# A change to a kernel

A Trainium2 kernel in raw Bass for eight cores. Each change is traced through the code before it is run; then its result is given, and at the end why.

## The inputs

From the reference program:

~~~python
D_MODEL = 1024
BATCH = 1
SEQ = 2048
DEPTH = 1
MIX_WIDTH = D_MODEL
CONV_WIDTH = MIX_WIDTH // 2
SSM_WIDTH = MIX_WIDTH - CONV_WIDTH
CONV_KERNEL = 31
SSM_GROUP = 16
SSM_GROUPS = SSM_WIDTH // SSM_GROUP
SSM_STATE = 64
IN_COLS = 2 * CONV_WIDTH + SSM_WIDTH
FFN_HIDDEN = ((8 * D_MODEL + 3 * 256 - 1) // (3 * 256)) * 256
DT_MIN = 1e-3
DT_MAX = 1e-1
NORM_EPS = 1e-6
kernel_name = "hybrid_conformer_s5_parallel_encoder"
_drawn_inputs = setup_inputs
def setup_inputs(seed: int = 0) -> dict:
    key = jax.random.key(seed)
    ks = jax.random.split(key, 24)
    f32 = jnp.float32
    L2 = (DEPTH, 2)
    def nrm(k, shape, scale):
        return jax.random.normal(k, shape, f32) * scale
    def gain(k, shape):
        return 1.0 + 0.05 * jax.random.normal(k, shape, f32)
    n_idx = jnp.arange(SSM_STATE, dtype=f32)
    a_im_base = jnp.broadcast_to(math.pi * n_idx, L2 + (SSM_GROUPS, SSM_STATE))
    return {
        "x": jax.random.normal(ks[0], (BATCH, SEQ, D_MODEL), f32),
        "mix_norm_pre": gain(ks[1], (DEPTH, D_MODEL)),
        "mix_norm_post": gain(ks[2], (DEPTH, D_MODEL)),
        "w_in": nrm(ks[3], (DEPTH, D_MODEL, IN_COLS), D_MODEL ** -0.5),
        "conv_dw_w": nrm(ks[4], (DEPTH, CONV_KERNEL, CONV_WIDTH), CONV_KERNEL ** -0.5),
        "conv_dw_b": nrm(ks[5], (DEPTH, CONV_WIDTH), 0.02),
        "conv_ln_g": gain(ks[6], (DEPTH, CONV_WIDTH)),
        "conv_ln_b": nrm(ks[7], (DEPTH, CONV_WIDTH), 0.02),
        "ssm_a_re": -0.5 + 0.01 * jax.random.normal(ks[8], L2 + (SSM_GROUPS, SSM_STATE), f32),
        "ssm_a_im": a_im_base + 0.01 * jax.random.normal(ks[9], L2 + (SSM_GROUPS, SSM_STATE), f32),
        "ssm_log_dt": jax.random.uniform(ks[10], L2 + (SSM_GROUPS,), f32, math.log(DT_MIN), math.log(DT_MAX)),
        "ssm_b_re": nrm(ks[11], L2 + (SSM_GROUPS, SSM_STATE, SSM_GROUP), (2 * SSM_GROUP) ** -0.5),
        "ssm_b_im": nrm(ks[12], L2 + (SSM_GROUPS, SSM_STATE, SSM_GROUP), (2 * SSM_GROUP) ** -0.5),
        "ssm_c_re": nrm(ks[13], L2 + (SSM_GROUPS, SSM_GROUP, SSM_STATE), (2 * SSM_STATE) ** -0.5),
        "ssm_c_im": nrm(ks[14], L2 + (SSM_GROUPS, SSM_GROUP, SSM_STATE), (2 * SSM_STATE) ** -0.5),
        "ssm_d": nrm(ks[15], (DEPTH, SSM_WIDTH), 1.0),
        "ssm_glu_w": nrm(ks[16], (DEPTH, SSM_WIDTH, SSM_WIDTH), SSM_WIDTH ** -0.5),
        "ssm_glu_b": nrm(ks[17], (DEPTH, SSM_WIDTH), 0.02),
        "w_out": nrm(ks[18], (DEPTH, MIX_WIDTH, D_MODEL), MIX_WIDTH ** -0.5),
        "ffn_norm_pre": gain(ks[19], (DEPTH, D_MODEL)),
        "ffn_norm_post": gain(ks[20], (DEPTH, D_MODEL)),
        "ffn_w_gate": nrm(ks[21], (DEPTH, D_MODEL, FFN_HIDDEN), D_MODEL ** -0.5),
        "ffn_w_up": nrm(ks[22], (DEPTH, D_MODEL, FFN_HIDDEN), D_MODEL ** -0.5),
        "ffn_w_down": nrm(ks[23], (DEPTH, FFN_HIDDEN, D_MODEL), FFN_HIDDEN ** -0.5),
    }
def setup_inputs(seed=0):
    import zlib
    import numpy as np
    out = dict(_drawn_inputs(seed))
    spreads = {}
    factors = {'conv_ln_b': 4.017,
     'ssm_a_re': 200.0,
     'ssm_glu_b': 8.0,
     'ssm_a_im': 34.608,
     'ssm_log_dt': 37.296,
     'ssm_b_re': 48.248,
     'ssm_b_im': 48.28,
     'ssm_c_re': 47.488,
     'ssm_c_im': 48.432}
    for name, (base, spread) in spreads.items():
        noise = np.random.default_rng([zlib.crc32(name.encode()), seed]).standard_normal(out[name].shape)
        drawn = base * np.exp(spread * noise) if base else spread * noise
        out[name] = __import__('jax').numpy.asarray(drawn.astype(out[name].dtype))
    for name, factor in factors.items():
        out[name] = (out[name] * factor).astype(out[name].dtype)
    return out
~~~

## The kernel

This version passes the check below. Parts that the changes do not touch are left out, as marked.

~~~python
import math
from contextlib import ExitStack
import concourse.bass as bass
from concourse import mybir
F32 = mybir.dt.float32
F32R = mybir.dt.float32r
I32 = mybir.dt.int32
ALU = mybir.AluOpType
ACT = mybir.ActivationFunctionType
P = 128
CORES = 8
EPS = 1e-6
MAGIC = 12582912.0
GROUPS, GROUP = 32, 16
CONV_TAPS = 31
CH = 8
GQ = 8
# ... lines 18 to 24 stand in the diff
SH, SPAN, SLOTS = 4, 284, 3
E_AT = (12, 15, 18, 21)
ROUND_AT = {22: 0, 23: 1, 24: 2, 25: 3, 26: 4, 28: 5, 30: 6}
ROWS_AT = (7, 8, 9, 11, 12, 13, 14, 15, 16, 18, 19, 21, 22, 23, 24, 25)
BC_AT = (9, 15, 23, 27)
WARM, WARM_X1 = 10, 9
HALF, HSIN, HABS, HCOS = 6, 7, 8, 18
SMALL = [("a_re", GROUPS), ("a_im", GROUPS), ("log_dt", GROUPS), ("mix_norm_pre", 8), ("ffn_norm_pre", 8),
         ("conv_ln_g", 4), ("conv_ln_b", 4), ("ssm_glu_b", 4), ("conv_dw_b", 4), ("carry_mask", CORES - 1),
         ("conv_dw_w", P)]
N_SMALL = sum(w for _, w in SMALL)
def hybrid_encoder(nc, t):
# ... lines 37 to 39 left out
    TOK, D = x_own.shape
    KD = D // P
# ... lines 42 to 44 left out
    G, H = GROUPS, GROUP
    NP_ = P // 2
    T = x_rows.shape[0]
    NC = T // CH
    OC = TOK // CH
    RC = NC - OC
    NSUP = RC // SUP
# ... lines 52 to 58 left out
    QUARTERS = G // GQ
    XPB = KD // 2
    STEPS = NBLK * KD
    BC = UB // CH
    PAIR = 2 * BC
    ROUNDS = NBLK // 2 * G // GR
    UNITS = ROUNDS // 2
    assert CH * H == P and 2 * NP_ == P and OC == SUP and NSUP == CORES - 1 and KD == 8 and NT == 2
    W_U, W_VG, W_GLU, W_OUT_C, W_OUT_S = 0, 4, 12, 14, 18
# ... lines 68 to 73 left out
        return nc.dram_tensor(name, shape, F32, kind="Internal").ap()
    u_d = scratch("u_scratch", [NBLK, G, H, CH, BC])
    t_d = scratch("t_scratch", [QUARTERS, H, 2 * CH, GQ * H])
    with ExitStack() as ctx:
        def sb(name, shape, dt=F32, scope=ctx):
            return scope.enter_context(nc.sbuf_tensor(name, shape, dt))
        def sem(name):
            return ctx.enter_context(nc.semaphore(name))
        def sems(name, n):
            return [sem(f"{name}{i}") for i in range(n)]
        def over(*layouts):
            made, sizes = [], []
            for layout in layouts:
                size = 0
                with ExitStack() as scope:
                    for name, shape, *dt in layout:
                        made.append(scope.enter_context(nc.sbuf_tensor(name, shape, *(dt or [F32]))))
                        size += -(-math.prod(shape[1:]) // 8) * 8
                sizes.append(size)
            sb("under_" + layouts[0][0][0], [P, max(sizes)])
            return made
# ... lines 95 to 101 left out
        at = 0
# ... lines 103 to 124 left out
        act_t = sb("act_t", [P, 2, TOK], F32, fscope)
        x1_diag = sb("x1_diag", [P, NT, P], F32, fscope)
        tmp = sb("tmp", [P, NT, D], F32, fscope)
        fscope.close()
        ef = sb("ef", [P, 2, G, P])
        f_sb, gg_odd, ccq = over([("f_sb", [P, 2, 2 * GQ, P])],
                                 [("gg_odd", [P, 2, GQ, H, CH]), ("ccq", [P, 2, G, 2, H])])
        dd, rstd_bc, rstd_diag, turned, lf, l0, taps, m_sb = over(
            [("dd", [H, G, H]), ("rstd_bc", [P, UB]), ("rstd_diag", [P, 4, P]), ("turned", [P, 2, P]),
             ("lf", [P, QUARTERS, 2, GQ, H]), ("l0", [H, QUARTERS, GQ, H])],
            [("taps", [P, CT, STRIDES * SH, LANES])],
            [("m_sb", [P, G, P])])
# ... lines 137 to 157 stand in the diff
            [("gg_even", [P, 2, GQ, H, CH]), ("bb", [P, 2, G, H]), ("pe", [P, 2, G, CH])],
            [("s_sb", [P, 2, 2, GQ, PAIR])],
            [("z_tok", [P, G // GR, P])])
        gg = lambda q: (gg_even, gg_odd)[q % 2]
        u_sb = sb("u_sb", [P, 2, GQ, PAIR])
        rows, x_cols, cin, cv, sig = over([("rows", [P, 2, D])], [("x_cols", [P, KD, CIN])],
                                          [("cin", [P, CT, CIN]), ("cv", [P, CT, TOK]), ("sig", [P, 2, CIN])])
        x_hi, x_lo, power_tmp, bi_t, _, u_st, t_hi, t_lo, cols, x_y = over(
            [("x_hi", [P, XR, UB], F32R), ("x_lo", [P, XR, UB], F32R),
             ("power_tmp", [P, 2, P]), ("bi_t", [P, 2, G, OC // RUN - 1]), ("beside_t", [P, 64]), ("u_st", [P, CT, UB])],
            [("t_hi", [P, KD, TOK], F32R), ("t_lo", [P, KD, TOK], F32R)],
            [("cols", [P, KD, CIN]), ("x_y", [P, 2, G, OC])])
# ... lines 170 to 194 left out
        def freed(n):
            kind, i = stream[n]
            step = 2 * i + 1
# ... lines 198 to 216 left out
        def weights_of_u_used(kk):
            step = STEPS - KD + 2 * kk + 1
            return x_used[step % XR], step // XR + 1
        def st_evacs(r, ri):
            early = min(r, ROUNDS // 2)
            return 8 * early + 4 * (r - early) + (ri + 1) * (4 if r < ROUNDS // 2 else 2)
        block = ctx.enter_context(nc.Block())
        @block.sync
        def _(sp):
            def store_u(b):
                for m in range(CT):
                    sp.wait_ge(s["u_evac"], CT * b + m + 1)
                    sp.dma_start(u_d[b, m * GQ:(m + 1) * GQ].rearrange("g h j c -> (g h) (j c)"), u_st[:, m, :])\
                        .then_inc(s["u_stored"], 16)
            def load_u(unit):
                pair, q = divmod(unit, QUARTERS)
                sp.wait_ge(s["u_stored"], 16 * CT * 2 * (pair + 1))
                if unit >= 2:
                    sp.wait_ge(s["st_ready"], 4 * (unit - 1))
                for half in range(2):
                    sp.dma_start(u_sb[:, unit % 2, :, half * BC:(half + 1) * BC],
# ... lines 238 to 243 stand in the diff
                sp.wait_ge(s["lf_done"], QUARTERS)
                for q in range(QUARTERS):
                    sp.dma_start(t_d[q, :, CH - 1:2 * CH - 1], lf[:, q, 1].rearrange("p g h -> p (g h)"))\
                        .then_inc(s["t_stored"], 16)
                sp.wait_ge(s["t_stored"], 16 * QUARTERS)
                for q in range(QUARTERS):
                    sp.dma_start(t_d[q, :, 0:CH], lf[:, q, 0].rearrange("p g h -> p (g h)"))\
                        .then_inc(s["t_placed"], 16)
            def store_lag0():
                sp.wait_ge(s["l_evac"], 1)
                sp.wait_ge(s["t_placed"], 16 * QUARTERS)
                for q in range(QUARTERS):
                    sp.dma_start(t_d[q, :, CH - 1], l0[:, q].rearrange("p g n -> p (g n)"))\
                        .then_inc(s["lag0_stored"], 16)
            def load_toeplitz(q):
                sp.wait_ge(s["lag0_stored"], 16 * QUARTERS)
                if q:
                    sp.wait_ge(s["m_laid"], q)
                else:
                    sp.wait_ge(s["own_normed"], KD)
# ... lines 264 to 266 left out
            def shift_columns(c):
                sp.wait_ge(s["c_done"], c + 1)
                if c >= SLOTS:
                    sp.wait_ge(s["conv_pe"], c - SLOTS + 1)
# ... lines 271 to 275 left out
            def load_residual():
                sp.wait_ge(s["scanned"], QUARTERS)
                for n in range(NT):
                    sp.dma_start(xb[:, n, :], x_own[n * P:(n + 1) * P, :]).then_inc(s["xb_landed"], 16)
                sp.wait_ge(s["xy_laid"], 2 * QUARTERS)
                for gain, n in ((gp_mix, "mix_norm_post"), (gp_ffn, "ffn_norm_post")):
                    sp.dma_start(gain[:], t[n][0].partition_broadcast(P)).then_inc(s["gp_in"], 16)
            load = lambda to, of: sp.dma_start(to, of).then_inc(s["consts_in"], 16)
            def load_w(kk):
                sp.dma_start(w_s[:, kk, :], w_units[W_U + kk]).then_inc(w_landed[kk], 16)
            def load_out_c(k):
                slot = out_slot(k)
                sp.wait_ge(*weights_of_u_used(slot))
                sp.dma_start(w_c[:, slot, :], w_units[W_OUT_C + k]).then_inc(c_landed[k], 16)
            def load_out_s(k):
                slot = out_slot(k)
                sp.wait_ge(s["conv_pe"], CT)
                sp.dma_start(w_s[:, slot, :], w_units[W_OUT_S + k]).then_inc(w_landed[slot], 16)
# ... lines 294 to 308 left out
            sp.dma_start(w_s[:, 0, 0:UB], w_units[W_U][:, 0:UB]).then_inc(s["w_first"], 16)
            sp.dma_start(raw[:, 0, 0:UB], x_units[0][:, 0:UB]).then_inc(s["x_first"], 16)
            sp.dma_start(w_s[:, 0, UB:D], w_units[W_U][:, UB:D]).then_inc(w_landed[0], 16)
            for n, (kind, i) in enumerate(stream):
                units = x_units if kind == "x" else w_units
                if n >= RAW:
                    sp.wait_ge(*freed(n - RAW))
                if n == 0:
                    sp.dma_start(raw[:, n, UB:D], units[i][:, UB:D]).then_inc(raw_landed[n], 16)
                else:
                    sp.dma_start(raw[:, n % RAW, :], units[i]).then_inc(raw_landed[n % RAW], 16)
                for piece in beside.get((kind, i), ()):
                    piece()
            for n in range(2 * NT):
                cols = slice(n % 2 * 512, (n % 2 + 1) * 512)
                sp.wait_ge(s["rows_added"], 2 * NT + n + 1)
                sp.dma_start(out[n // 2 * P:(n // 2 + 1) * P, cols], xb[:, n // 2, cols]).then_inc(s["out_stored"], 16)
            sp.wait_ge(s["out_stored"], 32 * NT)
        def gg_product(engine, q, o, n, c):
            qg = slice(GQ * q, GQ * q + GQ)
            shape = [P, GQ, H, CH]
            return engine.tensor_tensor(o, pe[:, n, qg, :].unsqueeze(2).broadcast_to(shape),
                                        bb[:, c, qg, :].unsqueeze(3).broadcast_to(shape), ALU.mult)
        whole = slice(0, P)
        def step(engine, link_, cur, prev, level, gs, o, b1, b2, shape):
            pr = qr_t[:, level:level + 1, gs]
            pi = qi_t[:, level, :, gs]
            if len(shape) == 4:
                pr, pi = pr.unsqueeze(3), pi.unsqueeze(3)
            link_(engine.tensor_tensor(b1, prev, pr.broadcast_to(shape), ALU.mult), False)
            link_(engine.tensor_tensor(b2, prev[:, ::-1], pi.broadcast_to(shape), ALU.mult))
# ... lines 340 to 375 stand in the diff
            engine.tensor_tensor(w_lo[:, i % RING, :], raw[:, n % RAW, :], w_hi[:, i % RING, :].bitcast(F32),
                                 ALU.subtract).then_inc(split_done[i % RING], 1)
        def f_part(engine, link_, q, part, scratch):
            qg = slice(GQ * q, GQ * q + GQ)
            shape = [P, GQ, H, CH]
            place_, g0 = f_at[q]
            pa = lambda n: pf[:, n, qg, :].unsqueeze(2).broadcast_to(shape)
            co = lambda n: cc[:, n, qg, :].unsqueeze(3).broadcast_to(shape)
            ri, k = divmod(part, 3)
            o = place_[:, ri, g0:g0 + GQ, :].rearrange("p g (h j) -> p g h j", j=CH)
            if k == 0:
                link_(engine.tensor_tensor(o, pa(0), co((0, 2)[ri]), ALU.mult))
            elif k == 1:
                link_(engine.tensor_tensor(scratch, pa(1), co((1, 0)[ri]), ALU.mult))
            else:
                link_(engine.tensor_tensor(o, o, scratch, ALU.subtract))
        @block.gpsimd
        def _(pool):
# ... lines 394 to 406 left out
            for half, d in ((slice(0, NP_), 0), (slice(NP_, P), 1)):
                pool.tensor_copy(ccq[half, 0, :, d], cc[half, 0]).then_inc(s["cq_ready"], 1)
                pool.tensor_copy(ccq[half, 1, :, d], cc[half, 2]).then_inc(s["cq_ready"], 1)
            pool.tensor_tensor(dd[:], dd[:], ident[0:H, 0:H].unsqueeze(1).broadcast_to([H, G, H]), ALU.mult)\
# ... lines 411 to 413 left out
                chained[0] += 1
                ins.then_inc(s["pool_chain"], 1)
                pool.wait_ge(s["pool_chain"], chained[0])
            def copy(o, a):
                chain(pool.tensor_copy(o, a))
            def negated(o, a):
# ... lines 420 to 427 stand in the diff
                chain(pool.tensor_tensor(out_re, p1, p2, ALU.subtract))
                product(p1, ar, bi)
                product(p2, ai, br)
                chain(pool.tensor_tensor(out_im, p1, p2, ALU.add))
            def powers_for_f():
# ... lines 433 to 483 stand in the diff
                    for parts, slots, at in ((fwd, slice(0, NSUP), 0), (bwd, slice(4, NSUP), 0), (bwd, slice(0, 4), 3)):
                        n = slots.stop - slots.start
                        of_sup = mask[parts, slots].unsqueeze(1).broadcast_to([NP_, G, n])
                        product(to[parts, :, at:at + n], of[parts, :, slots], of_sup)
                copy(ci_t[:, 1], ci_t[:, 0])
                negated(ci_t[:, 0], ci_t[:, 0])
# ... lines 490 to 498 stand in the diff
            pool.wait_ge(s["lane_ready"], 1)
            pool.wait_ge(s["lag0_stored"], 16 * QUARTERS)
            pool.wait_ge(s["u_evac"], CT * NBLK)
            shape = [P, STRIDES * SH, LANES]
            for c in range(CT):
                pool.tensor_tensor(taps[:, c], conv_w[:, c].unsqueeze(2).broadcast_to(shape),
                                   lane[:].unsqueeze(1).broadcast_to(shape), ALU.mult).then_inc(s["taps_laid"], 1)
            pool.wait_ge(s["mean_copied"], 1)
            for k in range(CT):
                pool.tensor_tensor(cv[:, k, :], cv[:, k, :], ln_mean, ALU.subtract).then_inc(s["dev_done"], 1)
# ... lines 509 to 518 left out
        def _(act):
            def scale_w(n):
# ... lines 521 to 525 left out
                act.activation(w_hi[:, i, cols], w_s[:, i, cols], ACT.Copy).then_inc(whi_done[i], 1)
            def split_hi(i):
# ... lines 528 to 530 left out
                act.activation(w_hi[:, i % RING, :], raw[:, n % RAW, :], ACT.Copy).then_inc(whi_done[i % RING], 1)
            def x_hi_step(n):
                at = place["x", n // 2]
                act.wait_ge(raw_landed[at % RAW], 16 * (at // RAW + 1))
# ... lines 535 to 552 left out
            def copy_bc(i):
# ... lines 554 to 556 left out
                act.activation(rstd_bc[:], ps[:, 4, :], ACT.Copy).then_inc(s["bc_copied"], 1)
            def evacuate_u(b, tiles=range(CT)):
                if b:
                    act.wait_ge(s["u_stored"], 16 * CT * b)
                for m in tiles:
                    if m < CT - 1:
                        act.wait_ge(s["u_ready"], (CT - 1) * b + m + 1)
                    else:
                        step = KD * b + KD - 1
                        act.wait_ge(x_used[step % XR], step // XR + 1)
                    act.activation(u_st[:, m, :], ps[:, m, :], ACT.Copy).then_inc(s["u_raw"], 1)
            def evacuate_e(q):
                for r in range(4):
                    act.wait_ge(s["et_ready"], 4 * q + r + 1)
                    g0 = GQ * q + 4 * (r % 2)
                    act.activation(ef[:, r // 2, g0:g0 + 4, :], ps[:, 6 + r % 2, :].rearrange("p (g n) -> p g n", g=4),
                                   ACT.Copy).then_inc(s["e_evac"], 1)
# ... lines 574 to 579 left out
            def lay_responses(q):
                act.wait_ge(s["lt_ready"], q + 1)
                act.activation(lf[:, q].rearrange("p f g h -> p g f h"),
                               ps[:, 5, 2 * P:4 * P].rearrange("p (g f h) -> p g f h", g=GQ, f=2), ACT.Copy)\
                    .then_inc(s["lf_done"], 1)
            def evacuate_states(r):
                unit = r // 2
                if r == 0:
                    act.wait_ge(s["l_ready"], QUARTERS)
                    act.wait_ge(s["et_ready"], 4 * QUARTERS)
                if unit >= 2:
                    act.wait_ge(s["folded"], unit - 1)
                gs = slice(GR * (r % 2), GR * (r % 2) + GR)
                g_own = slice(GR * r, GR * r + GR)
                first = OC if r < ROUNDS // 2 else 0
# ... lines 595 to 605 stand in the diff
                        act.activation(sw[NP_:P, ri, g_own, OC:0:-1], v[NP_:P, :, 0:OC], ACT.Copy)\
                            .then_inc(s["st_evac"], 1)
            def sines():
                act.wait_ge(s["angle_ready"], 1)
                act.activation(pv[:, HSIN], pv[:, HALF], ACT.Sin).then_inc(s["trig_ready"], 1)
                act.activation(pv[:, HABS], pv[:, HALF], ACT.Abs).then_inc(s["act_chain"], 1)
                act.wait_ge(s["act_chain"], 1)
                act.activation(pv[:, HCOS], pv[:, HABS], ACT.Sin, bias=halfpi[:, 0:1], scale=-1.0)\
# ... lines 614 to 657 left out
            def lay_m(q):
# ... lines 659 to 661 left out
                act.activation(m_sb[:, GQ * q:GQ * q + GQ, :].rearrange("p g (h j) -> p g h j", j=CH),
                               m_in[:].rearrange("p j (g h) -> p g h j", g=GQ), ACT.Copy).then_inc(s["m_laid"], 1)
# ... lines 664 to 667 left out
            def lay_xy(q):
                gs = slice(GQ * q, GQ * q + GQ)
                act.wait_ge(s["scanned"], q + 1)
                act.activation(x_y[0:NP_, :, gs, :], sw[0:NP_, :, gs, 0:OC], ACT.Copy).then_inc(s["xy_laid"], 1)
                act.activation(x_y[NP_:P, :, gs, :], sw[NP_:P, :, gs, OC - 1::-1], ACT.Copy).then_inc(s["xy_laid"], 1)
# ... lines 673 to 688 left out
            act.activation(ln_mean, ps[:, 0, 0:TOK], ACT.Copy).then_inc(s["mean_copied"], 1)
# ... lines 690 to 710 left out
            for half in range(2):
                act.wait_ge(s["y_ready"], half + 1)
# ... lines 713 to 715 left out
            act.activation(z_by_j[:, 0:CH // 2], ps[:, 6, :].rearrange("p (j k c) -> p j k c", j=CH // 2, k=CT),
                           ACT.Copy).then_inc(s["z_placed"], 1)
# ... lines 718 to 769 left out
        def _(v):
            made = [0]
            def link(ins, wait=True):
                made[0] += 1
                ins.then_inc(s["dve_chain"], 1)
                if wait:
                    v.wait_ge(s["dve_chain"], made[0])
# ... lines 777 to 785 left out
            def cmul(out_re, out_im, ar, ai, br, bi, shape):
                n = math.prod(shape[1:])
                pat = {2: "p (a) -> p a", 3: "p (a b) -> p a b"}[len(shape)]
                sizes = dict(zip("ab", shape[1:]))
                p1 = g1[:, 0:n].rearrange(pat, **sizes)
                p2 = g2[:, 0:n].rearrange(pat, **sizes)
                tt(p1, ar, br, ALU.mult)
                tt(p2, ai, bi, ALU.mult)
                tt(out_re, p1, p2, ALU.subtract)
                tt(p1, ar, bi, ALU.mult)
                tt(p2, ai, br, ALU.mult)
                tt(out_im, p1, p2, ALU.add)
            def low_x(n):
                at = place["x", n // 2] % RAW
                v.wait_ge(x_hi_done[n % XR], (n - KD) // XR + 1)
                v.tensor_tensor(x_lo[:, n % XR, :], raw[:, at, n % 2 * UB:(n % 2 + 1) * UB],
                                x_hi[:, n % XR, :].bitcast(F32), ALU.subtract).then_inc(x_lo_done[n % XR], 1)
            def low_w(n):
# ... lines 804 to 806 left out
                v.tensor_tensor(w_lo[:, i, cols], w_s[:, i, cols], w_hi[:, i, cols].bitcast(F32),
                                ALU.subtract).then_inc(split_done[i], 1)
# ... lines 809 to 823 left out
            dt_, xr, th, em, pow2, kk_, hs, c1, sn, ar1, ai, den, qr, qi, t1_, ar = (pv[:, n] for n in
                (0, 1, 2, 3, 4, 5, HSIN, 9, 10, 11, 12, 13, 14, 15, 16, 17))
            lr, li = lam_re, lam_im
            def discretise_1():
# ... lines 828 to 838 left out
                v.sem_inc(s["angle_ready"], 1)
# ... lines 840 to 867 left out
            def discretise_3():
# ... lines 869 to 878 left out
                v.sem_inc(s["step_powers"], 1)
# ... lines 880 to 885 left out
            def add_d():
                v.wait_ge(s["cq_ready"], 6)
                v.wait_ge(s["lag0_ready"], 1)
                v.tensor_tensor(l0[:].rearrange("p q g h -> p (q g h)"), ps[0:H, 5, :],
                                dd[:].rearrange("p g h -> p (g h)"), ALU.add).then_inc(s["l_evac"], 1)
            def real_products(q):
                if q >= 2:
                    v.wait_ge(s["l_ready"], q - 1)
                    v.wait_ge(s["et_ready"], 4 * (q - 1))
                p2 = g12[:].rearrange("p (g h j) -> p g h j", g=GQ, h=H)
                link(gg_product(v, q, gg(q)[:, 0], 0, 0))
                link(gg_product(v, q, p2, 1, 1))
                link(v.tensor_tensor(gg(q)[:, 0], gg(q)[:, 0], p2, ALU.subtract))
# ... lines 899 to 906 stand in the diff
                    v.wait_ge(s["l_ready"], QUARTERS)
                    v.wait_ge(s["et_ready"], 4 * QUARTERS)
# ... lines 909 to 915 stand in the diff
                v.wait_ge(s["std_ready"], i + 1)
                link(v.reciprocal(rstd_b[:, i, :], std_b[:, i, :]))
                if i:
                    v.wait_ge(s["bc_ready"], i)
                for n in range(4):
                    v.tensor_scalar(rstd_diag[:, n, :], ident[:], rstd_b[:, i, n:n + 1], float(CW), ALU.mult, ALU.mult)\
# ... lines 922 to 937 left out
            def normalise_columns():
                v.wait_ge(s["own_rstd"], 2)
                v.wait_ge(s["columns_in"], 16)
                for n in range(XR):
                    v.wait_ge(x_used[n], STEPS // XR)
                for k in range(KD):
                    v.scalar_tensor_tensor(out=cols[:, k, :], in0=x_cols[:, k, :], scalar=g_mix[:, k:k + 1],
# ... lines 945 to 954 stand in the diff
                runs = sw[:, :, :, 1:OC + 1].rearrange("p a g (i k) -> p a g i k", k=RUN)
                b1, b2 = (a.rearrange("p a g n -> p (a g n)")[:, 0:2 * G * (OC // RUN)]
                          .rearrange("p (a g i) -> p a g i", a=2, g=G) for a in (t1[:], t2[:]))
                for k in steps:
                    cur = runs[:, :, :, :, k]
                    complex_step(cur, runs[:, :, :, :, k - 1], 0, slice(0, G), [(whole, cur)], b1, b2,
                                 [P, 2, G, OC // RUN])
            def local_starts():
# ... lines 963 to 969 stand in the diff
                def scratch_of(*dims):
                    n = math.prod(dims)
                    names = "abcd"[:len(dims)]
                    pat = f"p ({' '.join(names)}) -> p {' '.join(names)}"
                    return (a.rearrange("p a g n -> p (a g n)")[:, 0:n].rearrange(pat, **dict(zip(names, dims)))
                            for a in (t1[:], t2[:]))
                b1, b2 = scratch_of(2, GQ, NSUP)
                shape = [P, 2, GQ, NSUP]
                link(v.tensor_tensor(b1, sup[:, :, gs], cr_t[:, gs].unsqueeze(1).broadcast_to(shape), ALU.mult), False)
                link(v.tensor_tensor(b2, sup[:, ::-1, gs], ci_t[:, :, gs], ALU.mult))
                link(v.tensor_tensor(b1, b1, b2, ALU.add))
                link(v.tensor_reduce(sw[:, :, gs, 0], b1, mybir.AxisListType.X, ALU.add))
                b1, b2 = scratch_of(2, GQ, OC // RUN - 1)
                shape = [P, 2, GQ, OC // RUN - 1]
                first = sw[:, :, gs, 0:1]
                to = sw[:, :, gs, RUN:OC:RUN]
                link(v.tensor_tensor(b1, first.broadcast_to(shape), br_t[:, gs].unsqueeze(1).broadcast_to(shape), ALU.mult),
                     False)
                link(v.tensor_tensor(b2, first[:, ::-1].broadcast_to(shape), bi_t[:, :, gs], ALU.mult))
                link(v.tensor_tensor(b1, b1, b2, ALU.add))
                link(v.tensor_tensor(to, to, b1, ALU.add))
                b1, b2 = scratch_of(2, GQ, OC // RUN, RUN - 1)
# ... lines 992 to 1005 stand in the diff
            def gate_conv(m):
                v.wait_ge(s["sig_done"], m + 1)
                v.tensor_tensor(cin[:, m, :], ps[:, 2 * (m % 2), 0:CIN], sig[:, m % 2, :], ALU.mult)\
                    .then_inc(s["c_done"], 1)
            v.wait_ge(s["pool_consts"], 3)
            v.wait_ge(s["ident_ready"], 1)
            v.wait_ge(s["small_in"], 16)
            v.tensor_reduce(lane[:], ident[:].rearrange("p (b n) -> p n b", b=SH), mybir.AxisListType.X, ALU.add)\
# ... lines 1014 to 1050 left out
            v.wait_ge(s["powers_made"], 1)
            output_matrices(0, 0)
            low_x(26)
            output_matrices(0, 1)
            output_matrices(1, 0)
            low_x(27)
            rstd_diagonals(3)
# ... lines 1058 to 1079 stand in the diff
            gate_conv(2)
# ... lines 1081 to 1103 stand in the diff
                .then_inc(s["z_placed"], 1)
            for k in range(CT):
                v.wait_ge(s["gate_done"], k + 1)
                v.wait_ge(s["z_placed"], 2)
                v.tensor_tensor(sg[:, k, :], sg[:, k, :], z_ch[:, k, :], ALU.mult).then_inc(s["s_done"], 1)
            def residual(n, col, bank, gain, before, ready, last=False):
                halves = [slice(a * 512, (a + 1) * 512) for a in range(2)]
                def with_gain(a):
                    v.wait_ge(s["row_squares"], before + a + 1)
                    if a == 0:
                        v.tensor_scalar(part[:, col:col + 1], ssq[:, 2 * col:2 * col + 1], 1.0 / D, EPS, ALU.mult, ALU.add)\
# ... lines 1115 to 1122 left out
                for a, cols in enumerate(halves):
# ... lines 1124 to 1126 left out
                    v.scalar_tensor_tensor(out=xb[:, n, cols], in0=tmp[:, n, cols], scalar=rstd[:, col:col + 1],
                                           in1=xb[:, n, cols], op0=ALU.mult, op1=ALU.add).then_inc(s["rows_added"], 1)
# ... lines 1129 to 1154 left out
        def _(pe_):
            def split_product(o, w, a, weights_first, start, stop):
                if weights_first:
                    parts = ((w[0], a[0]), (w[0], a[1]), (w[1], a[0]))
                else:
                    parts = ((a[0], w[0]), (a[0], w[1]), (a[1], w[0]))
# ... lines 1161 to 1174 left out
            def responses(q):
# ... lines 1176 to 1179 left out
                flat = lambda a: a.rearrange("p a b -> p (a b)")
                for g in range(GQ):
                    quad, at = slice(2 * H * (g % 4), 2 * H * (g % 4 + 1)), g // 4 * P
# ... lines 1183 to 1191 left out
            def lag_zero():
                pe_.wait_ge(s["lf_done"], QUARTERS)
# ... lines 1194 to 1198 left out
            def project_first_u(n):
                at = place["x", n // 2] % RAW
                pe_.wait_ge(s["scaled_done"], n + 1)
                pe_.wait_ge(*((s["x_first"], 16) if n == 0 else (raw_landed[at], 16 * (place["x", n // 2] // RAW + 1))))
# ... lines 1203 to 1208 left out
            def project_u(n):
                b, kd = divmod(n, KD)
                unit = W_U + kd // 2
                if b == 1:
                    pe_.wait_ge(split_done[unit], kd % 2 + 1)
# ... lines 1214 to 1241 left out
            def chunk_states(r):
                unit = r // 2
                q, g0 = unit % QUARTERS, GR * (r % 2)
                pe_.wait_ge(u_landed[unit % 2], 32 * (unit // 2 + 1))
                pe_.wait_ge(s["e_evac"], 4 * QUARTERS)
                for ri in range(2):
                    if r:
                        pe_.wait_ge(s["st_evac"], st_evacs(r - 1, ri))
# ... lines 1250 to 1377 left out
            pe_.wait_ge(s["st_evac"], st_evacs(ROUNDS - 1, 1))
            pe_.wait_ge(s["u_own_in"], 16)
            def y_round(r):
                q = r // 2
                pe_.wait_ge(s["xy_laid"], 2 * (q + 1))
                pe_.wait_ge(s["f_ready"], q + 1)
# ... lines 1384 to 1420 left out
            for n in range(NT):
                pe_.wait_ge(s["x1_ready"], n + 1)
                for bank in range(4):
                    for k in (bank, bank + 4):
                        at = k // 4 * TOK + n * P
# ... lines 1426 to 1510 left out
~~~

## The check

Each version is built for the chip and then run in the instruction-level simulator with its race detector on. The run must end, and the outputs must be finite and agree with the reference within bounds. A version can fail by a data race, a semaphore race, a deadlock, NaN or inf, wrong values, a read of memory that it has not written, or a refusal by the build. The simulator fills memory that was never written with NaN and refuses most reads of bytes that still belong to an earlier tile.

## Change 1, to the kernel above

~~~diff
--- before.py
+++ after.py
@@ -18,7 +18,6 @@
 GR = 4
 SUP = 32
 RUN = 8
-LEVELS = 5
 HALO = 16
 UB = 512
 RAW, RING, XR = 4, 4, 4
@@ -137,21 +136,21 @@
         f_at = [(f_sb, 0), (f_sb, GQ), (ef, 0), (ef, GQ)]
         u_own = sb("u_own", [P, G, OC])
         pf = sb("pf", [P, 2, G, CH])
-        qr_t = sb("qr_t", [P, LEVELS + 1, G])
-        qi_t = sb("qi_t", [P, LEVELS + 1, 2, G])
-        ar_t = sb("ar_t", [P, G, RUN])
-        ai_t = sb("ai_t", [P, 2, G, RUN])
+        qr_t = sb("qr_t", [P, 2, G])
+        qi_t = sb("qi_t", [P, 2, 2, G])
+        sup_re = sb("sup_re", [P, G, SUP])
+        sup_im = sb("sup_im", [P, G, SUP])
         br_t = cst[:, 0:3 * G].rearrange("p (g n) -> p g n", n=OC // RUN - 1)
-        pt = sb("pt", [P, GQ, H, CH])
+        pt = u_own[:].rearrange("p g c -> p (g c)").rearrange("p (g h j) -> p g h j", g=GQ, h=H)
         sup = sb("sup", [P, 2, G, NSUP])
         b_in, own_rstd, m_in, sg = over(
             [("b_in", [P, 2, G, H])], [("own_rstd", [P, CIN])], [("m_in", [P, CH, P])],
             [("sg", [P, CT, TOK])])
         sw, gp_mix, gp_ffn = over([("sw", [P, 2, G, OC + 1])], [("gp_mix", [P, D]), ("gp_ffn", [P, D])])
-        pv, pvi, pw, g12, t1, t2, chunk_pw, _, ci_t, cr_t, xb, z_ch = over(
+        pv, pvi, pw, g12, t1, t2, t12, wide_tmp, _, ci_t, cr_t, xb, z_ch = over(
             [("pv", [P, 24, G]), ("pvi", [P, G], I32), ("pw", [P, 2, CH + 1, G]), ("g12", [P, 2 * G * H])],
-            [("t1", [P, 2, GQ, PAIR // 2]), ("t2", [P, 2, GQ, PAIR // 2])],
-            [("chunk_pw", [P, 2, RUN, G]), ("after_chunk_pw", [P, 2 * GQ * PAIR - 2 * RUN * G + 352]), ("ci_t", [P, 2, G, NSUP]), ("cr_t", [P, G, NSUP])],
+            [("t1", [P, 2, GQ, PAIR // 2]), ("t2", [P, 2, GQ, PAIR // 2])], [("t12", [P, 2, GQ, PAIR])],
+            [("wide_tmp", [P, 2, RUN * G]), ("after_wide_tmp", [P, 2 * GQ * PAIR - 2 * RUN * G + 352]), ("ci_t", [P, 2, G, NSUP]), ("cr_t", [P, G, NSUP])],
             [("xb", [P, NT, D]), ("z_ch", [P, CT, TOK])])
         g1, g2 = g12[:, 0:G * H], g12[:, G * H:2 * G * H]
         gg_even, bb, pe, s_sb, z_tok = over(
@@ -238,6 +237,7 @@
                                  u_d[2 * pair + half, q * GQ:(q + 1) * GQ].rearrange("g h j c -> (h j) g c"))\
                         .then_inc(u_landed[unit % 2], 16)
             def load_own_u():
+                sp.wait_ge(s["f_ready"], 2)
                 sp.dma_start(u_own[:], u_d[0, :, :, :, 0:OC].rearrange("g h j c -> (h j) g c"))\
                     .then_inc(s["u_own_in"], 16)
             def store_responses():
@@ -340,36 +340,24 @@
             link_(engine.tensor_tensor(b1, b1, b2, ALU.add))
             for parts, to in o:
                 link_(engine.tensor_tensor(to, cur[parts], b1[parts], ALU.add))
-        def fold_unit(engine, link_, unit, b1, b2, levels):
-            pair, q = divmod(unit, QUARTERS)
-            gs = slice(GQ * q, GQ * q + GQ)
-            n = (PAIR if pair else PAIR - OC) // SUP
-            runs = s_sb[:, unit % 2, :, :, 0:n * SUP]
-            if levels[0] == LEVELS - 1:
-                engine.wait_ge(s["st_evac"], st_evacs(2 * unit + 1, 1))
-            for level in levels:
-                half = n << level
-                cur, prev = runs[:, :, :, SUP * n - half:], runs[:, :, :, SUP * n - 2 * half:SUP * n - half]
-                of = lambda a: a.rearrange("p a g n -> p a (g n)")[:, :, 0:GQ * half]\
-                    .rearrange("p a (g n) -> p a g n", g=GQ)
-                step(engine, link_, cur, prev, level, gs, [(whole, cur)], of(b1), of(b2), [P, 2, GQ, half])
-        def sum_unit(engine, link_, unit, b1, b2):
+        def fold_unit(engine, link_, unit, b):
             pair, q = divmod(unit, QUARTERS)
             gs = slice(GQ * q, GQ * q + GQ)
             n = (PAIR if pair else PAIR - OC) // SUP
             at = 3 if pair else 0
-            shape = [P, GQ, n, RUN]
-            left = s_sb[:, unit % 2, :, :, (SUP - RUN) * n:SUP * n].rearrange("p a g (k m) -> p a g m k", k=RUN)
-            flat = lambda b: b.rearrange("p a g n -> p (a g n)")[:, 0:2 * GQ * n * RUN]
-            parts = lambda b: flat(b).rearrange("p (a g m k) -> p a g m k", a=2, g=GQ, m=n)
+            shape = [P, GQ, n, SUP]
+            parts = lambda a: a.rearrange("p a g (m w) -> p a g m w", w=SUP)
+            left = parts(s_sb[:, unit % 2, :, :, 0:n * SUP])
+            b = parts(b[:, :, :, 0:n * SUP])
+            over_sups = lambda power: power[:, gs].unsqueeze(2).broadcast_to(shape)
+            engine.wait_ge(s["st_evac"], st_evacs(2 * unit + 1, 1))
             for ri in range(2):
-                link_(engine.tensor_tensor(parts(b1)[:, ri], left[:, ri],
-                                           ar_t[:, gs, ::-1].unsqueeze(2).broadcast_to(shape), ALU.mult), False)
+                link_(engine.tensor_tensor(b[:, ri], left[:, 1 - ri], over_sups(sup_im), ALU.mult), ri == 1)
             for ri in range(2):
-                link_(engine.tensor_tensor(parts(b2)[:, ri], left[:, 1 - ri],
-                                           ai_t[:, ri, gs, ::-1].unsqueeze(2).broadcast_to(shape), ALU.mult), ri == 1)
-            link_(engine.tensor_tensor(flat(b1), flat(b1), flat(b2), ALU.add))
-            link_(engine.tensor_reduce(sup[:, :, gs, at:at + n], parts(b1), mybir.AxisListType.X, ALU.add))
+                link_(engine.tensor_tensor(left[:, ri], left[:, ri], over_sups(sup_re), ALU.mult), ri == 1)
+            link_(engine.tensor_tensor(left[:, 0], left[:, 0], b[:, 0], ALU.subtract), False)
+            link_(engine.tensor_tensor(left[:, 1], left[:, 1], b[:, 1], ALU.add))
+            link_(engine.tensor_reduce(sup[:, :, gs, at:at + n], left, mybir.AxisListType.X, ALU.add))
         def low_part(engine, i):
             n = place["w", i]
             engine.wait_ge(whi_done[i % RING], splits(i))
@@ -420,8 +408,8 @@
                 chain(pool.tensor_scalar(o, a, -1.0, None, ALU.mult))
             def product(o, a, b):
                 chain(pool.tensor_tensor(o, a, b, ALU.mult))
-            def cmul(out_re, out_im, ar, ai, br, bi, n):
-                p1, p2 = ((power_tmp[:, i, 0:n * G].rearrange("p (n g) -> p n g", g=G) if n > 1 else power_tmp[:, i, 0:G])
+            def cmul(out_re, out_im, ar, ai, br, bi, n, by=power_tmp):
+                p1, p2 = ((by[:, i, 0:n * G].rearrange("p (n g) -> p n g", g=G) if n > 1 else by[:, i, 0:G])
                           for i in range(2))
                 product(p1, ar, br)
                 product(p2, ai, bi)
@@ -433,51 +421,45 @@
                 for ri in range(2):
                     copy(pf[0:NP_, ri], pw[0:NP_, ri, 1:CH + 1].rearrange("p j g -> p g j"))
                     copy(pf[NP_:P, ri], pw[NP_:P, ri, CH:0:-1].rearrange("p j g -> p g j"))
-            q_re, q_im = qr_t, qi_t[:, :, 1]
-            def doubled_powers():
-                copy(q_re[:, 0], pw[:, 0, CH])
-                copy(q_im[:, 0], pw[:, 1, CH])
-                for n in range(1, LEVELS + 1):
-                    cmul(q_re[:, n], q_im[:, n], q_re[:, n - 1], q_im[:, n - 1], q_re[:, n - 1], q_im[:, n - 1], 1)
-                negated(qi_t[:, :, 0], q_im)
-            def multiples(n, m, of_re, of_im):
+            by_power = lambda a: a[:].rearrange("p g w -> p w g")[:, ::-1]
+            a_re, a_im = by_power(sup_re), by_power(sup_im)
+            def multiples(n, m, of_re, of_im, by):
                 new, low, last = slice(n + 1, n + 1 + m), slice(1, m + 1), slice(n, n + 1)
                 if m > 1:
                     wide = lambda a: a[:, last].broadcast_to([P, m, G])
-                    cmul(of_re[:, new], of_im[:, new], of_re[:, low], of_im[:, low], wide(of_re), wide(of_im), m)
+                    cmul(of_re[:, new], of_im[:, new], of_re[:, low], of_im[:, low], wide(of_re), wide(of_im), m, by)
                 else:
-                    cmul(of_re[:, n + 1], of_im[:, n + 1], of_re[:, 1], of_im[:, 1], of_re[:, n], of_im[:, n], 1)
+                    cmul(of_re[:, n + 1], of_im[:, n + 1], of_re[:, 1], of_im[:, 1], of_re[:, n], of_im[:, n], 1, by)
             def chunk_powers():
-                a_re, a_im = chunk_pw[:, 0], chunk_pw[:, 1]
                 chain(pool.memset(a_re[:, 0], 1.0))
                 chain(pool.memset(a_im[:, 0], 0.0))
-                copy(a_re[:, 1], q_re[:, 0])
-                copy(a_im[:, 1], q_im[:, 0])
+                copy(a_re[:, 1], pw[:, 0, CH])
+                copy(a_im[:, 1], pw[:, 1, CH])
                 n = 1
-                while n < RUN - 1:
-                    m = min(n, RUN - 1 - n)
-                    multiples(n, m, a_re, a_im)
+                while n < SUP - 1:
+                    m = min(n, RUN, SUP - 1 - n)
+                    multiples(n, m, a_re, a_im, wide_tmp)
                     n += m
-                copy(ar_t[:], a_re.rearrange("p k g -> p g k"))
-                copy(ai_t[:, 1], a_im.rearrange("p k g -> p g k"))
-                negated(ai_t[:, 0], ai_t[:, 1])
+            def step_and_run_powers():
+                for n, power in enumerate((1, RUN)):
+                    copy(qr_t[:, n], a_re[:, power])
+                    copy(qi_t[:, n, 1], a_im[:, power])
+                negated(qi_t[:, :, 0], qi_t[:, :, 1])
             def start_powers():
-                at = RUN.bit_length() - 1
-                for n in range(2):
-                    copy(br_t[:, :, n], q_re[:, at + n])
-                    copy(bi_t[:, 1, :, n], q_im[:, at + n])
-                cmul(br_t[:, :, 2], bi_t[:, 1, :, 2], q_re[:, at], q_im[:, at], q_re[:, at + 1], q_im[:, at + 1], 1)
+                runs = slice(SUP - 1 - RUN, None, -RUN)
+                copy(br_t, sup_re[:, :, runs])
+                copy(bi_t[:, 1], sup_im[:, :, runs])
                 negated(bi_t[:, 0], bi_t[:, 1])
             def carry_powers():
                 c_re, c_im = (ci_t[:, ri].rearrange("p g n -> p n g")[:, ::-1] for ri in range(2))
                 chain(pool.memset(c_re[:, 0], 1.0))
                 chain(pool.memset(c_im[:, 0], 0.0))
-                copy(c_re[:, 1], q_re[:, LEVELS])
-                copy(c_im[:, 1], q_im[:, LEVELS])
+                half = SUP // 2
+                cmul(c_re[:, 1], c_im[:, 1], a_re[:, half], a_im[:, half], a_re[:, half], a_im[:, half], 1)
                 n = 1
                 while n < NSUP - 1:
                     m = min(n, NSUP - 1 - n)
-                    multiples(n, m, c_re, c_im)
+                    multiples(n, m, c_re, c_im, power_tmp)
                     n += m
                 fwd, bwd = slice(0, NP_), slice(NP_, P)
                 for to, of in ((cr_t, ci_t[:, 0]), (ci_t[:, 0], ci_t[:, 1])):
@@ -490,9 +472,10 @@
             pool.wait_ge(s["small_in"], 16)
             pool.wait_ge(s["step_powers"], 1)
             powers_for_f()
-            doubled_powers()
+            pool.sem_inc(s["powers_made"], 1)
             chunk_powers()
             pool.sem_inc(s["powers_made"], 1)
+            step_and_run_powers()
             start_powers()
             carry_powers()
             pool.sem_inc(s["powers_made"], 1)
@@ -595,11 +578,10 @@
                 for ri in range(2):
                     act.wait_ge(s["st_ready"], 2 * r + ri + 1)
                     v = ps[:, 6 + ri, :].rearrange("p (g c) -> p g c", g=GR)
-                    to = s_sb[:, unit % 2, ri, gs, 0:PAIR - first]\
-                        .rearrange("p g (w m) -> p g m w", w=SUP)
-                    far = v[:, :, first:PAIR].rearrange("p g (m w) -> p g m w", w=SUP)
+                    to = s_sb[:, unit % 2, ri, gs, 0:PAIR - first]
+                    far = v[:, :, first:PAIR]
                     act.activation(to[0:NP_], far[0:NP_], ACT.Copy).then_inc(s["st_evac"], 1)
-                    act.activation(to[NP_:P, :, ::-1, ::-1], far[NP_:P], ACT.Copy).then_inc(s["st_evac"], 1)
+                    act.activation(to[NP_:P, :, ::-1], far[NP_:P], ACT.Copy).then_inc(s["st_evac"], 1)
                     if first:
                         act.activation(sw[0:NP_, ri, g_own, 1:OC + 1], v[0:NP_, :, 0:OC], ACT.Copy)\
                             .then_inc(s["st_evac"], 1)
@@ -899,8 +881,8 @@
                 v.sem_inc(s["gg_made"], 1)
             def imaginary_products(q):
                 link(gg_product(v, q, gg(q)[:, 1], 0, 1))
-                link(gg_product(v, q, pt[:], 1, 0))
-                link(v.tensor_tensor(gg(q)[:, 1], gg(q)[:, 1], pt[:], ALU.add))
+                link(gg_product(v, q, pt, 1, 0))
+                link(v.tensor_tensor(gg(q)[:, 1], gg(q)[:, 1], pt, ALU.add))
                 v.sem_inc(s["gg_made"], 1)
             def output_matrices(q, ri):
                 if q < 2:
@@ -909,7 +891,8 @@
                 else:
                     v.wait_ge(s["st_ready"], 4 * (QUARTERS + q - 2 + 1))
                 for product in range(3 * ri, 3 * ri + 3):
-                    f_part(v, link, q, product, pt[:])
+                    f_part(v, link, q, product, pt if q < 2 else t1[:].rearrange("p a g n -> p (a g n)")
+                           .rearrange("p (g h j) -> p g h j", g=GQ, h=H))
                 if ri:
                     v.sem_inc(s["f_ready"], 1)
             def rstd_diagonals(i):
@@ -945,10 +928,8 @@
                                            in1=own_rstd[:], op0=ALU.mult, op1=ALU.mult).then_inc(s["own_normed"], 1)
             def complex_step(*args):
                 step(v, link, *args)
-            def fold(unit, levels=(LEVELS - 1, LEVELS - 2)):
-                fold_unit(v, link, unit, t1[:], t2[:], levels)
-            def fold_rest(unit):
-                sum_unit(v, link, unit, t1[:], t2[:])
+            def fold(unit):
+                fold_unit(v, link, unit, t12[:])
                 v.sem_inc(s["folded"], 1)
             def scan_runs(steps):
                 v.wait_ge(s["st_evac"], st_evacs(ROUNDS // 2 - 1, 1))
@@ -963,7 +944,7 @@
                 for i in range(2, OC // RUN):
                     b1, b2 = (a.rearrange("p a g n -> p (a g n)")[:, 0:2 * G].rearrange("p (a g) -> p a g", a=2)
                               for a in (t1[:], t2[:]))
-                    complex_step(sw[:, :, :, RUN * i], sw[:, :, :, RUN * (i - 1)], RUN.bit_length() - 1, slice(0, G),
+                    complex_step(sw[:, :, :, RUN * i], sw[:, :, :, RUN * (i - 1)], 1, slice(0, G),
                                  [(whole, sw[:, :, :, RUN * i])], b1, b2, [P, 2, G])
             def scan_quarter(q):
                 gs = slice(GQ * q, GQ * q + GQ)
@@ -992,14 +973,16 @@
                 shape = [P, GQ, OC // RUN, RUN - 1]
                 runs = sw[:, :, gs, 0:OC].rearrange("p a g (i k) -> p a g i k", k=RUN)
                 first, to = runs[:, :, :, :, 0:1], runs[:, :, :, :, 1:RUN]
+                in_run = slice(SUP - 2, SUP - 1 - RUN, -1)
                 for ri in range(2):
                     link(v.tensor_tensor(b1[:, ri], first[:, ri].broadcast_to(shape),
-                                         ar_t[:, gs, 1:RUN].unsqueeze(2).broadcast_to(shape), ALU.mult), False)
+                                         sup_re[:, gs, in_run].unsqueeze(2).broadcast_to(shape), ALU.mult), False)
                 for ri in range(2):
                     link(v.tensor_tensor(b2[:, ri], first[:, 1 - ri].broadcast_to(shape),
-                                         ai_t[:, ri, gs, 1:RUN].unsqueeze(2).broadcast_to(shape), ALU.mult), ri == 1)
-                flat = lambda b: b.rearrange("p a b c d -> p (a b c d)")
-                link(v.tensor_tensor(flat(b1), flat(b1), flat(b2), ALU.add))
+                                         sup_im[:, gs, in_run].unsqueeze(2).broadcast_to(shape), ALU.mult), ri == 1)
+                flat = lambda b: b.rearrange("p b c d -> p (b c d)")
+                for ri, op in enumerate((ALU.subtract, ALU.add)):
+                    link(v.tensor_tensor(flat(b1[:, ri]), flat(b1[:, ri]), flat(b2[:, ri]), op), ri == 1)
                 for ri in range(2):
                     link(v.tensor_tensor(to[:, ri], to[:, ri], b1[:, ri], ALU.add), ri == 1)
                 v.sem_inc(s["scanned"], 1)
@@ -1058,22 +1041,20 @@
             scale_u(2)
             output_matrices(1, 1)
             low_x(28)
+            v.wait_ge(s["powers_made"], 2)
             fold(0)
             low_x(29)
-            fold_rest(0)
             fold(1)
             low_x(30)
-            fold_rest(1)
             add_d()
             low_x(31)
             fold(2)
             left_rstd()
             normalise_columns()
             scale_u(3)
-            fold_rest(2)
             fold(3)
-            fold_rest(3)
             gate_conv(0)
+            v.wait_ge(s["powers_made"], 3)
             scan_runs(range(1, RUN // 2))
             gate_conv(1)
             scan_runs(range(RUN // 2, RUN))
@@ -1081,23 +1062,18 @@
             local_starts()
             fold(4)
             gate_conv(3)
-            fold_rest(4)
-            v.wait_ge(s["powers_made"], 2)
             scan_quarter(0)
             output_matrices(2, 0)
             fold(5)
-            fold_rest(5)
             scan_quarter(1)
             output_matrices(2, 1)
             fold(6)
-            fold_rest(6)
             v.wait_ge(s["lstd_ready"], 1)
             v.reciprocal(ln_rstd, ln_std).then_inc(s["lrstd_ready"], 1)
             output_matrices(3, 0)
             output_matrices(3, 1)
             scan_quarter(2)
             fold(7)
-            fold_rest(7)
             scan_quarter(3)
             v.wait_ge(s["zt_ready"], 2)
             v.tensor_copy(z_by_j[:, CH // 2:CH], ps[:, 7, :].rearrange("p (j k c) -> p j k c", j=CH // 2, k=CT))\
~~~

### Trace

1. The diff, hunk by hunk.
 - `LEVELS` is removed.
 - `qr_t` and `qi_t` shrink to two levels. `ar_t` and `ai_t` become `sup_re` and `sup_im` [P, 32, 32]. `pt` becomes a view of `u_own`. In the `over` block, `t12` is added and `chunk_pw` becomes `wide_tmp`.
 - `load_own_u` waits `f_ready` 2.
 - `fold_unit` replaces the level fold plus `sum_unit`.
 - Pool `cmul` takes `by`. The powers are rebuilt up to 31, and `powers_made` now has three increments.
 - `evacuate_states` writes natural order instead of m/w order.
 - `imaginary_products` and `output_matrices` use the new `pt`, or `t1` for q >= 2.
 - `local_starts` takes level 1, and `scan_quarter` reads `sup_re`/`sup_im`.
 - The DVE order drops `fold_rest` and moves the waits on `powers_made`.

2. Space, per partition in fp32 words. Removed: `qr_t` 128, `qi_t` 256, `ar_t` 256, `ai_t` 512, `pt` 1024, in all 2176. Added: 2048. The total shrinks by 128 words, and the `over` block keeps its length: `wide_tmp` is 2·256 = 512 words, the same as `chunk_pw`. The unpacked names match the layouts in order: four, then `t1, t2`, `t12`, then `wide_tmp, _, ci_t, cr_t`, then `xb, z_ch`.

3. Offsets in that block. `pv` is 0–768, `pvi` to 800, `pw` 800–1376, `g12` 1376–2400. `t12` is 0–2048, and `t1` and `t2` are 1024 each. `wide_tmp` is 0–512, and `ci_t` begins at 512 + 1536 + 352 = 2400. So `t12` meets `pw` and `wide_tmp` but neither `ci_t` nor `cr_t`.

4. Could DVE write `t12` while Pool still uses `pw` or `wide_tmp`? Pool runs `powers_for_f`, increments, runs `chunk_powers`, increments again. After that `step_and_run_powers` and `start_powers` touch only `sup_*`, `qr_t`, `qi_t`, `br_t`, `bi_t`; `carry_powers` uses the default `power_tmp`. Each Pool op is chained with a wait, so value 2 means all users of `pw` and `wide_tmp` completed. `v.wait_ge(s["powers_made"], 2)` stands immediately before `fold(0)`.

5. `wide_tmp` also lies on `pv[0:16]`. The Pool writes follow `pool.wait_ge(s["step_powers"], 1)`, and `discretise_3` makes that increment. The region is exactly the former `chunk_pw`, which Pool wrote after the same wait; the lines that last read `pv` are partly left out, so nothing further is claimed.

6. Powers. `a_re[:, n]` is `sup_re[:, :, 31 - n]`. n = 1: m = 1 gives power 2. n = 2: m = 2 gives 3, 4. n = 4: 5–8. n = 8: m = 8 gives 9–16. n = 16: m = 8 gives 17–24. n = 24: m = 7 gives 25–31. The loop stops at 31, every slot is written, and 8·32 = 256 words just fit each half of `wide_tmp`.

7. Derived powers. `qr_t` levels 0 and 1 are powers 1 and 8; `scan_runs` uses level 0 and `local_starts` uses 1. `slice(23, None, -8)` gives w = 23, 15, 7, or powers 8, 16, 24, three columns as `br_t` holds. `carry_powers` squares power 16 into 32. Its later m is at most 2, within the four G-wide places of `power_tmp`.

8. Fold order. For NP_:P the old reversal of both m and w equals the flat reversal `::-1`, so each chunk now sits at m·32 + w. Weight w is power 31 − w, the oldest chunk getting the largest. `b[:,0]` = imaginary state × im, then real = real·re − b0; `b[:,1]` = real state × im, then imaginary = imag·re + b1. The signs are right although `sup_im` holds no negated half.

9. Fold hazards. Both b products read both halves before either is overwritten; the second is linked with a wait on the full `dve_chain` count. The in-place products wait likewise, then the subtract and add, then the reduce. Unit 0 uses n = 3, words 0–96 of 128, exactly what ACT wrote with `PAIR - first` = 96; unit 4 and later use n = 4 and all 128. The last unit, 7, waits `st_evacs(15, 1)`. `folded` is raised after the reduce completes, so ACT's reuse of an `s_sb` half is ordered.

10. Shapes. Each product has three free dims, [8, n, 32]. The reduce takes [2, 8, n, 32], four free dims as the old call also presented; the a and g strides are 1024 and 128, so they even merge. Broadcast and negative steps occur on operands of VectorE and GpSimd in SBUF only.

11. `scan_quarter`: `slice(30, 23, -1)` yields w = 30…24, seven entries, powers 1…7, matching RUN − 1. Subtract for real and add for imaginary agree with the cross products. `br_t`, `bi_t`, `cr_t`, `qr_t` are covered by `powers_made` 3 before the first `scan_runs`; `fold(3)` earlier needs only value 2.

12. `pt` on `u_own`: 32·32 = 8·16·8 = 1024 words. Is the DMA into it ordered after the last DVE use? `output_matrices` for q < 2 waits `l_ready` QUARTERS, so every `imaginary_products` is over by then. `f_ready` 2 comes after `output_matrices(1, 1)`, whose ops are all linked with waits. The SP wait therefore orders the write. For q = 2, 3 the scratch is `t1`, 1024 words, used only on DVE between linked ops, before `scanned` lets `xb` load.

13. Could SP's new wait deadlock? `f_ready` 2 needs `low_x(27)`, hence x unit 13 loaded by this same SP queue. Should `load_own_u` sit before that load, SP would wait for ever. Its place in `beside` is left out. `load_own_u` has no `u_stored` wait, so it plausibly follows `load_u(0)`; units 0 and 1 are folded around `low_x(28)` to `low_x(30)`, suggesting a late place. That remains unproved either way.

14. PE reads `u_own` after `u_own_in` 16, behind the last state evacuation, so a later load only delays it.

15. No printed line yields a fault. The riskiest new access is the DMA into `u_own` over the `pt` scratch, closed by `sp.wait_ge(s["f_ready"], 2)`. The residual risk is that same wait's unseen position on SP, a hang if too early. The forecast is a pass.

Verdict before the run: it passes the check (chance of passing: 77 in 100).

### Result

The version passed the check. It also gave the right result on a Trainium2 chip.

## Why change 1 passed

A near version failed with a data race:

~~~text
RaceCondition: Single-core race (core 0)
READ(qr_t) without proper synchronization with prior op WRITE(qr_t) which is Pool instruction #62, but this READ is only synchronized with Pool instructions through #61.
Prior Instruction I-572 :  PL TensorCopy out=[dt.float32@qr_t_set:[[64, 128], [1, 32]]] in=[dt.float32@sup_re_set+30:[[1024, 128], [32, 32]]]  update:S[pool_chain]++1
Current Instruction I-2139 : DVE TensorTensor wait:S[st_evac]>=64 out=[dt.float32@t1_set:[[1024, 128], [1, 256]]] in=[dt.float32@sw_set+1:[[2112, 128], [33, 64], [8, 4]], dt.float32@qr_t_set:[[64, 128], [0, 2], [1, 32], [0, 4]]] op=AluOpType.mult  update:S[dve_chain]++1
~~~

From that version to this one:

~~~diff
--- before.py
+++ after.py
@@ -473,4 +473,5 @@
             pool.wait_ge(s["step_powers"], 1)
             powers_for_f()
+            pool.sem_inc(s["powers_made"], 1)
             chunk_powers()
             pool.sem_inc(s["powers_made"], 1)
@@ -1041,4 +1042,5 @@
             output_matrices(1, 1)
             low_x(28)
+            v.wait_ge(s["powers_made"], 2)
             fold(0)
             low_x(29)
@@ -1053,4 +1055,5 @@
             fold(3)
             gate_conv(0)
+            v.wait_ge(s["powers_made"], 3)
             scan_runs(range(1, RUN // 2))
             gate_conv(1)
@@ -1060,5 +1063,4 @@
             fold(4)
             gate_conv(3)
-            v.wait_ge(s["powers_made"], 2)
             scan_quarter(0)
             output_matrices(2, 0)
~~~

The easiest place to break is the `qr_t`/`qi_t` hand-over from Pool to DVE. The old `doubled_powers()` filled them before Pool's first `powers_made` increment, so the first wait covered `scan_runs`. Now `step_and_run_powers()` copies powers 1 and 8 out of `sup_re`/`sup_im` after `chunk_powers()`.

The near version had two increments, after `chunk_powers()` and after `carry_powers()`. DVE had only the wait for 1 ahead of `output_matrices(0, 0)`, and reached its wait for 2 just before `scan_quarter(0)`, after `scan_runs`. The message shows it: I-572 is Pool #62, the copy from `sup_re_set+30` (power 1) to `qr_t`; I-2139 is ordered only through #61. Its `st_evac` wait of 64 equals `st_evacs(ROUNDS // 2 - 1, 1)` = 8·7 + 2·4, the wait in `scan_runs`.

Here an increment follows `powers_for_f()`, `fold(0)` waits for 2 (the `sup` powers made, `pw` and `wide_tmp` free for `t12`), and `v.wait_ge(s["powers_made"], 3)` stands before the first `scan_runs`. Every Pool write of these tables is chained ahead of the third increment. The rule is the Trainium skill's: engines run in parallel and synchronize only through semaphores.

The trace in hindsight. The forecast was right. Step 11 decided it with "covered by powers_made 3 before the first `scan_runs`", and step 4 closed `t12` against `pw` and `wide_tmp`.

Step 10 is false: "negative steps occur on operands of VectorE and GpSimd in SBUF only". The changed `act.activation(to[NP_:P, :, ::-1], far[NP_:P], ACT.Copy)` has a negative step on a ScalarE output.

Step 13 left open where `load_own_u` stands in `beside`, on left-out lines, and its "plausibly follows" was a guess. The pass settles that the new `f_ready` wait does not hang. Step 5 rested partly on left-out reads of `pv`.

To carry over. When a change moves the making of a table to after an existing semaphore increment, recount which increment now covers each table and check that every reader on another engine, the earliest included, waits for that count.
